# Reordering of the router tail in the MoE layer: expert counts, first expert's row index, and gate weights

A Trainium2 kernel in raw Bass, reviewed for correctness before it was run.

## The reference

~~~python
import jax
import jax.numpy as jnp
from jax import lax
import numpy as np
D_MODEL = 1024
BATCH = 1
SEQ = 128
DEPTH = 2
DEC_BATCH = 1
DEC_SEQ = 256
PAST_LEN = 128
GRID_W = 64
HEAD_DIM = 64
ROPE_BASE = 10000.0
QBLOCK = 128
A_HEADS = 8
A_KV_HEADS = 2
WINDOW = 128
B_HEADS = 8
B_DK = 64
B_DV = 64
RET_CHUNK = 128
C_HEADS = 16
NB_ROWS = 8
NB_COLS = 16
D_FF = 2816
N_EXPERTS = 8
TOP_K = 2
D_FF_EXPERT = 2816
N_EVEN = (DEPTH + 1) // 2
N_ODD = DEPTH // 2
EPS = 1e-6
NEG = -1e30
A_Q = A_HEADS * HEAD_DIM
A_KV = A_KV_HEADS * HEAD_DIM
B_QK = B_HEADS * B_DK
B_V = B_HEADS * B_DV
IN_EVEN = A_Q + 2 * A_KV + 2 * B_QK + 2 * B_V
MIX_EVEN = A_Q + B_V
C_W = C_HEADS * HEAD_DIM
kernel_name = 'hybrid_diffusion_prefix_step'
def _rmsnorm(x, g):
    xf = x.astype(jnp.float32)
    y = xf * lax.rsqrt(jnp.mean(xf * xf, axis=-1, keepdims=True) + EPS)
    return (y * g.astype(jnp.float32)).astype(x.dtype)
def _adaln(cvec, w, b):
    m = (jax.nn.silu(cvec) @ w + b).reshape(-1, 1, 6 * D_MODEL)
    return jnp.split(m, 6, axis=-1)
def _modulate(h, shift, scale):
    return h * (1 + scale) + shift
def _rotate_half(x, ang):
    f = ang.shape[-1]
    xf = x.astype(jnp.float32)
    x1, x2 = xf[..., :f], xf[..., f:]
    cos = jnp.cos(ang)[:, None, :]
    sin = jnp.sin(ang)[:, None, :]
    return jnp.concatenate([x1 * cos - x2 * sin, x1 * sin + x2 * cos], axis=-1).astype(x.dtype)
def _rope2d(x):
    T = x.shape[1]
    half = HEAD_DIM // 2
    nf = half // 2
    t = jnp.arange(T)
    row = (t // GRID_W).astype(jnp.float32)
    col = (t % GRID_W).astype(jnp.float32)
    inv = ROPE_BASE ** (-jnp.arange(nf, dtype=jnp.float32) / nf)
    return jnp.concatenate([_rotate_half(x[..., :half], row[:, None] * inv),
                            _rotate_half(x[..., half:], col[:, None] * inv)], axis=-1)
def _softmax_sink(s, sink):
    if sink is None:
        return jax.nn.softmax(s, axis=-1)
    col = jnp.broadcast_to(sink, s.shape[:-1] + (1,))
    return jax.nn.softmax(jnp.concatenate([col, s], axis=-1), axis=-1)[..., 1:]
def _context_attention(q, k, v, sink):
    B, L, H, d = q.shape
    G = k.shape[2]
    rep = H // G
    nb = L // QBLOCK
    qb = q.reshape(B, nb, QBLOCK, G, rep, d).transpose(1, 0, 2, 3, 4, 5)
    sink_b = None if sink is None else sink.astype(jnp.float32).reshape(1, G, rep, 1, 1)
    def block(qblk):
        s = jnp.einsum('bqgrd,bkgd->bgrqk', qblk, k, preferred_element_type=jnp.float32) * d ** -0.5
        p = _softmax_sink(s, sink_b)
        return jnp.einsum('bgrqk,bkgd->bqgrd', p.astype(v.dtype), v)
    o = lax.map(block, qb)
    return o.transpose(1, 0, 2, 3, 4, 5).reshape(B, L, H * d)
def _window_attention(q, k, v, ck, cv, sink):
    B, T, H, d = q.shape
    G = k.shape[2]
    rep = H // G
    nb = T // QBLOCK
    Lc = ck.shape[1]
    def band(x):
        xp = jnp.pad(x, ((0, 0), (QBLOCK, QBLOCK), (0, 0), (0, 0))).reshape(B, nb + 2, QBLOCK, G, d)
        return jnp.concatenate([xp[:, :-2], xp[:, 1:-1], xp[:, 2:]], axis=2)
    kb, vb = band(k), band(v)
    qb = q.reshape(B, nb, QBLOCK, G, rep, d)
    scale = d ** -0.5
    s_loc = jnp.einsum('bnqgrd,bnkgd->bngrqk', qb, kb, preferred_element_type=jnp.float32) * scale
    s_ctx = jnp.einsum('bnqgrd,bkgd->bngrqk', qb, ck, preferred_element_type=jnp.float32) * scale
    n = jnp.arange(nb)[:, None, None]
    qpos = n * QBLOCK + jnp.arange(QBLOCK)[None, :, None]
    kpos = n * QBLOCK - QBLOCK + jnp.arange(3 * QBLOCK)[None, None, :]
    mask = (jnp.abs(kpos - qpos) <= WINDOW) & (kpos >= 0) & (kpos < T)
    s_loc = jnp.where(mask[None, :, None, None], s_loc, NEG)
    sink_b = sink.astype(jnp.float32).reshape(1, 1, G, rep, 1, 1)
    p = _softmax_sink(jnp.concatenate([s_ctx, s_loc], axis=-1), sink_b).astype(v.dtype)
    o = (jnp.einsum('bngrqk,bkgd->bnqgrd', p[..., :Lc], cv)
         + jnp.einsum('bngrqk,bnkgd->bnqgrd', p[..., Lc:], vb))
    return o.reshape(B, T, H * d)
def _retention_scan(q, k, v, log_g, s0):
    B, H, T, dk = q.shape
    dv = v.shape[-1]
    C = RET_CHUNK
    n = T // C
    idx = jnp.arange(C, dtype=jnp.float32)
    lg = log_g[:, None]
    q_dec = jnp.exp(lg * (idx + 1.0))[:, :, None]
    k_dec = jnp.exp(lg * (C - 1.0 - idx))[:, :, None]
    diff = idx[:, None] - idx[None, :]
    dmask = jnp.where(diff >= 0, jnp.exp(log_g[:, None, None] * jnp.maximum(diff, 0.0)), 0.0)
    chunk_dec = jnp.exp(log_g * C)[:, None, None]
    def chunks(x):
        return x.reshape(B, H, n, C, x.shape[-1]).transpose(2, 0, 1, 3, 4)
    def step(S, inp):
        qc, kc, vc = inp
        att = jnp.einsum('bhqd,bhkd->bhqk', qc, kc) * dmask
        o = jnp.einsum('bhqk,bhkv->bhqv', att, vc) + jnp.einsum('bhqd,bhdv->bhqv', qc * q_dec, S)
        S = S * chunk_dec + jnp.einsum('bhkd,bhkv->bhdv', kc * k_dec, vc)
        return S, o
    S, o = lax.scan(step, s0, (chunks(q), chunks(k), chunks(v)))
    return o.transpose(1, 2, 0, 3, 4).reshape(B, H, T, dv), S
def _retention_branch(qr, kr, vr, gr, lg_f, lg_b, s0f, s0b):
    B, L, _ = qr.shape
    def heads(x, dh):
        return x.reshape(B, L, B_HEADS, dh).transpose(0, 2, 1, 3).astype(jnp.float32)
    q = heads(qr, B_DK)
    k = heads(kr, B_DK) * B_DK ** -0.5
    v = heads(vr, B_DV)
    lf = jax.nn.log_sigmoid(lg_f.astype(jnp.float32))
    lb = jax.nn.log_sigmoid(lg_b.astype(jnp.float32))
    of, sf = _retention_scan(q, k, v, lf, s0f.astype(jnp.float32))
    ob, sb = _retention_scan(q[:, :, ::-1], k[:, :, ::-1], v[:, :, ::-1], lb, s0b.astype(jnp.float32))
    o = of + ob[:, :, ::-1]
    mu = jnp.mean(o, axis=-1, keepdims=True)
    var = jnp.mean(jnp.square(o - mu), axis=-1, keepdims=True)
    o = (o - mu) * lax.rsqrt(var + EPS)
    o = o.transpose(0, 2, 1, 3).reshape(B, L, B_V).astype(gr.dtype)
    return jax.nn.silu(gr) * o, sf.astype(qr.dtype), sb.astype(qr.dtype)
def _even_project(h, w_in):
    B, L, _ = h.shape
    sizes = [A_Q, A_KV, A_KV, B_QK, B_QK, B_V, B_V]
    offs = [int(o) for o in np.cumsum(sizes)[:-1]]
    qa, ka, va, qr, kr, vr, gr = jnp.split(h @ w_in, offs, axis=-1)
    qa = qa.reshape(B, L, A_HEADS, HEAD_DIM)
    ka = ka.reshape(B, L, A_KV_HEADS, HEAD_DIM)
    va = va.reshape(B, L, A_KV_HEADS, HEAD_DIM)
    return qa, ka, va, qr, kr, vr, gr
def _even_mixer_context(h, w_in, w_out, sink, lg_f, lg_b):
    B = h.shape[0]
    qa, ka, va, qr, kr, vr, gr = _even_project(h, w_in)
    oa = _context_attention(qa, ka, va, sink)
    zero = jnp.zeros((B, B_HEADS, B_DK, B_DV), jnp.float32)
    orr, sf, sb = _retention_branch(qr, kr, vr, gr, lg_f, lg_b, zero, zero)
    out = jnp.concatenate([oa, orr], axis=-1) @ w_out
    return out, ka, va, sf, sb
def _even_mixer_latent(h, ck, cv, s0f, s0b, w_in, w_out, sink, lg_f, lg_b):
    qa, ka, va, qr, kr, vr, gr = _even_project(h, w_in)
    oa = _window_attention(_rope2d(qa), _rope2d(ka), va, ck, cv, sink)
    orr, _, _ = _retention_branch(qr, kr, vr, gr, lg_f, lg_b, s0f, s0b)
    return jnp.concatenate([oa, orr], axis=-1) @ w_out
def _odd_project(h, w_qkv):
    B, L, _ = h.shape
    q, k, v = jnp.split(h @ w_qkv, 3, axis=-1)
    shp = (B, L, C_HEADS, HEAD_DIM)
    return q.reshape(shp), k.reshape(shp), v.reshape(shp)
def _odd_mixer_context(h, w_qkv, w_out):
    q, k, v = _odd_project(h, w_qkv)
    return _context_attention(q, k, v, None) @ w_out, k, v
def _neighborhood_attention(q, k, v, ck, cv, rpb):
    B, T, H, d = q.shape
    R = T // GRID_W
    WR = min(NB_ROWS, R)
    Lc = ck.shape[1]
    r = jnp.arange(R)
    krow = jnp.clip(r - WR // 2, 0, R - WR)[:, None] + jnp.arange(WR)[None, :]
    cq = jnp.arange(GRID_W)
    cstart = jnp.clip(cq - NB_COLS // 2, 0, GRID_W - NB_COLS)
    col_ok = (cq[None, :] >= cstart[:, None]) & (cq[None, :] < cstart[:, None] + NB_COLS)
    qg = q.reshape(B, R, GRID_W, H, d)
    kg = k.reshape(B, R, GRID_W, H, d)[:, krow]
    vg = v.reshape(B, R, GRID_W, H, d)[:, krow]
    scale = d ** -0.5
    s_nb = jnp.einsum('brqhd,brjkhd->brhqjk', qg, kg, preferred_element_type=jnp.float32) * scale
    dr = krow - r[:, None] + NB_ROWS - 1
    dc = jnp.clip(cq[None, :] - cq[:, None], 1 - NB_COLS, NB_COLS - 1) + NB_COLS - 1
    bias = rpb.astype(jnp.float32)[:, dr[:, None, :, None], dc[None, :, None, :]]
    s_nb = s_nb + bias.transpose(1, 0, 2, 3, 4)[None]
    s_nb = jnp.where(col_ok[:, None, :], s_nb, NEG).reshape(B, R, H, GRID_W, WR * GRID_W)
    s_ctx = jnp.einsum('brqhd,bkhd->brhqk', qg, ck, preferred_element_type=jnp.float32) * scale
    p = jax.nn.softmax(jnp.concatenate([s_ctx, s_nb], axis=-1), axis=-1).astype(v.dtype)
    p_nb = p[..., Lc:].reshape(B, R, H, GRID_W, WR, GRID_W)
    o = (jnp.einsum('brhqk,bkhd->brqhd', p[..., :Lc], cv)
         + jnp.einsum('brhqjk,brjkhd->brqhd', p_nb, vg))
    return o.reshape(B, T, H * d)
def _odd_mixer_latent(h, ck, cv, w_qkv, w_out, rpb):
    q, k, v = _odd_project(h, w_qkv)
    return _neighborhood_attention(q, k, v, ck, cv, rpb) @ w_out
def _swiglu(h, w_gu, w_down):
    g, u = jnp.split(h @ w_gu, 2, axis=-1)
    return (jax.nn.silu(g) * u) @ w_down
def _moe(h, w_router, w_gu, w_down):
    logits = jnp.einsum('bld,de->ble', h, w_router, preferred_element_type=jnp.float32)
    top_v, top_i = lax.top_k(logits, TOP_K)
    gates = jax.nn.softmax(top_v, axis=-1)
    comb = jnp.sum(jax.nn.one_hot(top_i, N_EXPERTS, dtype=jnp.float32) * gates[..., None], axis=-2)
    comb = comb.astype(h.dtype)
    out = jnp.zeros_like(h)
    for e in range(N_EXPERTS):
        out = out + comb[..., e:e + 1] * _swiglu(h, w_gu[e], w_down[e])
    return out
def setup_inputs(seed: int = 0) -> dict:
    key = jax.random.key(seed)
    ks = jax.random.split(key, 32)
    def nrm(i, shape, scale):
        return jax.random.normal(ks[i], shape, jnp.float32) * scale
    D = D_MODEL
    base = jnp.asarray(np.log(2.0 ** (5 + np.arange(B_HEADS)) - 1.0), jnp.float32)
    return {
        'x_prompt': nrm(0, (BATCH, SEQ, D), 1.0),
        'x_sample': nrm(1, (DEC_BATCH, DEC_SEQ, D), 1.0),
        'cache_a_k': nrm(2, (DEC_BATCH, N_EVEN, PAST_LEN, A_KV_HEADS, HEAD_DIM), 1.0),
        'cache_a_v': nrm(3, (DEC_BATCH, N_EVEN, PAST_LEN, A_KV_HEADS, HEAD_DIM), 1.0),
        'state_ret_fwd': nrm(4, (DEC_BATCH, N_EVEN, B_HEADS, B_DK, B_DV), 1.0),
        'state_ret_bwd': nrm(5, (DEC_BATCH, N_EVEN, B_HEADS, B_DK, B_DV), 1.0),
        'cache_c_k': nrm(6, (DEC_BATCH, N_ODD, PAST_LEN, C_HEADS, HEAD_DIM), 1.0),
        'cache_c_v': nrm(7, (DEC_BATCH, N_ODD, PAST_LEN, C_HEADS, HEAD_DIM), 1.0),
        'c': nrm(8, (DEC_BATCH, D), 1.0),
        'c_ctx': nrm(9, (D,), 1.0),
        'mod_w': nrm(10, (DEPTH, D, 6 * D), D ** -0.5),
        'mod_b': nrm(11, (DEPTH, 6 * D), 0.02),
        'norm1_g': 1.0 + nrm(12, (DEPTH, D), 0.02),
        'norm2_g': 1.0 + nrm(13, (DEPTH, D), 0.02),
        'final_g': 1.0 + nrm(14, (D,), 0.02),
        'ev_w_in': nrm(15, (N_EVEN, D, IN_EVEN), D ** -0.5),
        'ev_w_out': nrm(16, (N_EVEN, MIX_EVEN, D), MIX_EVEN ** -0.5),
        'ev_sink': nrm(17, (N_EVEN, A_HEADS), 0.5),
        'ev_ret_logit_fwd': base + nrm(18, (N_EVEN, B_HEADS), 0.1),
        'ev_ret_logit_bwd': base + nrm(19, (N_EVEN, B_HEADS), 0.1),
        'ev_ffn_w_gu': nrm(20, (N_EVEN, D, 2 * D_FF), D ** -0.5),
        'ev_ffn_w_down': nrm(21, (N_EVEN, D_FF, D), D_FF ** -0.5),
        'od_w_qkv': nrm(22, (N_ODD, D, 3 * C_W), D ** -0.5),
        'od_w_out': nrm(23, (N_ODD, C_W, D), C_W ** -0.5),
        'od_rpb': nrm(24, (N_ODD, C_HEADS, 2 * NB_ROWS - 1, 2 * NB_COLS - 1), 0.1),
        'od_w_router': nrm(25, (N_ODD, D, N_EXPERTS), D ** -0.5),
        'od_moe_w_gu': nrm(26, (N_ODD, N_EXPERTS, D, 2 * D_FF_EXPERT), D ** -0.5),
        'od_moe_w_down': nrm(27, (N_ODD, N_EXPERTS, D_FF_EXPERT, D), D_FF_EXPERT ** -0.5),
    }
def reference(x_prompt, x_sample, cache_a_k, cache_a_v, state_ret_fwd, state_ret_bwd, cache_c_k, cache_c_v,
              c, c_ctx, mod_w, mod_b, norm1_g, norm2_g, final_g, ev_w_in, ev_w_out, ev_sink,
              ev_ret_logit_fwd, ev_ret_logit_bwd, ev_ffn_w_gu, ev_ffn_w_down, od_w_qkv, od_w_out, od_rpb,
              od_w_router, od_moe_w_gu, od_moe_w_down):
    xp, xs = x_prompt, x_sample
    a_k, a_v, r_f, r_b, c_k, c_v = [], [], [], [], [], []
    for i in range(DEPTH):
        j = i // 2
        mp = _adaln(c_ctx, mod_w[i], mod_b[i])
        ms = _adaln(c, mod_w[i], mod_b[i])
        hp = _modulate(_rmsnorm(xp, norm1_g[i]), mp[0], mp[1])
        hs = _modulate(_rmsnorm(xs, norm1_g[i]), ms[0], ms[1])
        if i % 2 == 0:
            op, ka, va, sf, sb = _even_mixer_context(hp, ev_w_in[j], ev_w_out[j], ev_sink[j],
                                                     ev_ret_logit_fwd[j], ev_ret_logit_bwd[j])
            os_ = _even_mixer_latent(hs, cache_a_k[:, j], cache_a_v[:, j], state_ret_fwd[:, j],
                                     state_ret_bwd[:, j], ev_w_in[j], ev_w_out[j], ev_sink[j],
                                     ev_ret_logit_fwd[j], ev_ret_logit_bwd[j])
            a_k.append(ka)
            a_v.append(va)
            r_f.append(sf)
            r_b.append(sb)
        else:
            op, kc, vc = _odd_mixer_context(hp, od_w_qkv[j], od_w_out[j])
            os_ = _odd_mixer_latent(hs, cache_c_k[:, j], cache_c_v[:, j], od_w_qkv[j], od_w_out[j], od_rpb[j])
            c_k.append(kc)
            c_v.append(vc)
        xp = xp + mp[2] * op
        xs = xs + ms[2] * os_
        hp = _modulate(_rmsnorm(xp, norm2_g[i]), mp[3], mp[4])
        hs = _modulate(_rmsnorm(xs, norm2_g[i]), ms[3], ms[4])
        if i % 2 == 0:
            fp = _swiglu(hp, ev_ffn_w_gu[j], ev_ffn_w_down[j])
            fs = _swiglu(hs, ev_ffn_w_gu[j], ev_ffn_w_down[j])
        else:
            fp = _moe(hp, od_w_router[j], od_moe_w_gu[j], od_moe_w_down[j])
            fs = _moe(hs, od_w_router[j], od_moe_w_gu[j], od_moe_w_down[j])
        xp = xp + mp[5] * fp
        xs = xs + ms[5] * fs
    y_prompt = _rmsnorm(xp, final_g)
    y_sample = _rmsnorm(xs, final_g)
    new_a_k = jnp.stack(a_k, axis=1)
    new_a_v = jnp.stack(a_v, axis=1)
    new_ret_fwd = jnp.stack(r_f, axis=1)
    new_ret_bwd = jnp.stack(r_b, axis=1)
    new_c_k = jnp.stack(c_k, axis=1)
    new_c_v = jnp.stack(c_v, axis=1)
    return (y_prompt, y_sample, new_a_k, new_a_v, new_ret_fwd, new_ret_bwd, new_c_k, new_c_v)
_drawn_inputs = setup_inputs
def setup_inputs(seed=0):
    import zlib
    import numpy as np
    out = dict(_drawn_inputs(seed))
    spreads = {}
    factors = {'final_g': 7.888, 'ev_sink': 8.0, 'od_rpb': 3.055}
    for name, (base, spread) in spreads.items():
        noise = np.random.default_rng([zlib.crc32(name.encode()), seed]).standard_normal(out[name].shape)
        drawn = base * np.exp(spread * noise) if base else spread * noise
        out[name] = jnp.asarray(drawn.astype(out[name].dtype))
    for name, factor in factors.items():
        out[name] = (out[name] * factor).astype(out[name].dtype)
    return out
~~~

## The kernel before

This version passed the check below.

Parts that the change does not touch are left out, as marked.

~~~python
from contextlib import ExitStack
import numpy as np
import concourse.bass as bass
from concourse import mybir
F32 = mybir.dt.float32
F32R = mybir.dt.float32r
I32 = mybir.dt.int32
U32 = mybir.dt.uint32
ALU = mybir.AluOpType
ACT = mybir.ActivationFunctionType
AX = mybir.AxisListType.X
P = 128
D = 1024
KD = D // P
T = 3
DH = 64
GRID_W = 64
A_HEADS, A_KV_HEADS, B_HEADS, C_HEADS = 8, 2, 8, 16
A_Q, A_KV, B_W = A_HEADS * DH, A_KV_HEADS * DH, B_HEADS * DH
NB_ROWS, NB_COLS = 8, 16
C_W = C_HEADS * DH
IN_EVEN = A_Q + 2 * A_KV + 4 * B_W
O_QA, O_KA, O_VA = 0, A_Q, A_Q + A_KV
O_QR = O_VA + A_KV
O_KR, O_VR, O_GR = O_QR + B_W, O_QR + 2 * B_W, O_QR + 3 * B_W
FF = 2816
E = 8
EPS = 1e-6
NEG = -1e30
SCALE = DH ** -0.5
RAW = 6
HL = 3
BLK = 1024
SB = 4
FS = 512
NS = -(-FF // FS)
FF_PH = []
# ... lines 38 to 42 left out
GB = FF_PH[-1][2] + FF_PH[-1][3]
DB = FF // P
EB = GB + DB
RM = 11
OV = 32
CAP = P + OV
XT = 2
FAR = 1 << 20
MODS, MOD_PER, MOD_FROM = 12, 2, 4
IN_COLUMNS = [0, 1, 3, 4, 6, 7, 9, 10]
IN_ROWS = [_q for _q in range(MODS) if _q not in IN_COLUMNS]
IN_BLOCKS = IN_EVEN * KD // BLK
B_OUT0 = IN_BLOCKS
B_FFN = B_OUT0 + 2 * SB
B_QKV = B_FFN + EB
B_OUT1 = B_QKV + 6 * SB
B_MOE = B_OUT1 + 2 * SB
MOD_AFTER = {}
for _j in range(2 * KD, 6 * KD):
    MOD_AFTER.setdefault(MOD_FROM + (_j - 2 * KD) // MOD_PER, []).append(_j)
SEQ = [("m", _j) for _j in range(2 * KD)] + [("w", _b) for _b in range(HL)]
# ... lines 64 to 70 left out
POS = {_x: _p for _p, _x in enumerate(SEQ)}
assert len(POS) == MODS * KD + B_MOE
MOD_IN_ATT = {3 + _i: 7 * KD + _i for _i in range(2 * KD)}
assert EB % RM == 0 and T * P - CAP <= XT * P
assert IN_EVEN % 512 == 256 and EB % RAW == 0 and EB % HL == 0
PADW = 127
DR = 7
GATE_AT = 3
CONSTS = {}
_at = 0
for _name, _n in (("ident", P), ("ones", P), ("before", P), ("slots", CAP), ("experts", E), ("orow", E), ("tok", T), ("sel", 6 * P),
                  ("ropec", 2 * DH), ("ropes", 2 * DH), ("mask0", 2 * 3 * P), ("ahead", P), ("behind", P),
                  ("is_ahead", P), ("is_behind", P), ("decay_at", 2 * P), ("kcol", 2), ("cmask", GRID_W)):
    CONSTS[_name] = (_at, _n)
    _at += _n
NCONST = _at
def constants():
# ... lines 88 to 92 left out
    put("ident", np.eye(P))
    put("ones", np.ones((P, P)))
    put("before", i[:, None] < i[None, :])
    put("slots", np.tile(np.arange(CAP), (P, 1)))
    put("experts", np.tile(np.arange(E), (P, 1)))
    put("tok", (np.arange(T)[None, :] * P + i[:, None]) - FAR)
    put("orow", np.tile(np.arange(E) * OV - P - FAR, (P, 1)))
# ... lines 100 to 120 left out
    put("decay_at", np.tile(np.concatenate([i + 1, P - i]), (P, 1)))
# ... lines 122 to 128 left out
def build(nc, a, outs):
# ... lines 130 to 133 left out
    mods = nc.dram_tensor("mods_scratch", [MODS, P, 2 * P], F32).ap()
    over = nc.dram_tensor("over_scratch", [E * OV, D], F32).ap()
    rows = nc.dram_tensor("rows_scratch", [T * P, D], F32).ap()
    padded = nc.dram_tensor("rpb_scratch", [C_HEADS * DR, PADW], F32).ap()
    with ExitStack() as ctx:
        def sem(name):
            return ctx.enter_context(nc.semaphore(name))
# ... lines 141 to 149 left out
        first = ctx.enter_context(nc.sbuf_tensor("first", [P, 16], F32))
# ... lines 151 to 169 left out
        posm = sb("posm", [P, T, E + 1])
        counts = sb("counts", [1, E + 1], I32)
        gk = sb("gk", [P, 2, T])
        orow = sb("orow", [P, 2, T], U32)
# ... lines 174 to 213 left out
        m2 = sb("m2", [P, T, E])
        msk = sb("msk", [P, T, E])
        rt = sb("rt", [P, 8, T])
        om = sb("om", [P, 2, T, E])
# ... lines 218 to 257 left out
        SS = sb("SS", [P, 2, 4, DH])
# ... lines 259 to 278 left out
        cm = sb("cm", [P, GRID_W])
        assert max(ff_top, top0, top[0], moe_top) <= nc.sbuf_usable_end, (ff_top, top0, top[0], nc.sbuf_usable_end)
        ps = ctx.enter_context(nc.psum_tensor("ps", [P, 8, 512], F32))
        def cst(name):
            o, n = CONSTS[name]
            base = CONSTS["ropec"][0]
            return keep[:, o:o + n] if o < base else more[:, o - base:o - base + n]
        ident = cst("ident")
        w_loaded = [sem(f"w_loaded{i}") for i in range(RAW)]
        hi_done = sem("hi_done")
# ... lines 289 to 414 left out
        pos_ps = sem("pos_ps")
        routed = sem("routed")
        acc_z = sem("acc_z")
        oh_v = sem("oh_v")
# ... lines 419 to 491 left out
        IN_CH = chunks(range(IN_BLOCKS), IN_EVEN)
        QKV_CH = chunks(range(B_QKV, B_OUT1), 3 * C_W)
        OUT_CH = [chunks(range(B_OUT0, B_FFN), D), chunks(range(B_OUT1, B_MOE), D)]
        def mod_bank(q):
            return 6 + q % 2 if q < 6 else 4 if q < 9 else 6
        MOD_DONE = {b: js[-1] // KD for b, js in MOD_AFTER.items() if js[-1] % KD == KD - 1}
        TURN_LO = [0, 8, 14, 22, 30, 36, 44]
        TURN_HI = [0, 16, 22, 38, 54, 60, 76]
        TURN_OF = (0, 2, 3, 5)
        X_BANK = ((2, 0, 1), (3, 4, 5))
        X_ORDER = [(0, 0), (0, 1), (1, 0), (1, 1), (2, 0), (3, 0), (2, 1), (3, 1)] + \
                  [(k, c) for k in range(4, KD) for c in range(2)]
        X_TILE0 = 1 + X_ORDER.index((3, 0))
        X_READY = [1 + max(X_ORDER.index((k, c)) for c in range(2)) for k in range(KD)]
# ... lines 506 to 510 left out
        BEFORE = [sum(p % RAW == s for p in range(len(SEQ))) * 16 for s in range(RAW)]
        G_END = {ph[2] + ph[3]: ph[0] for ph in FF_PH if ph[1] == 0}
        U_END = {ph[2] + ph[3]: ph[0] for ph in FF_PH if ph[1] == 1}
        TURN = {ph[2] + ph[3] - 1: ph[0] - 1 for ph in FF_PH if ph[1] == 0 and ph[0]}
# ... lines 515 to 518 left out
        WIDTH = {ph[0]: ph[5] for ph in FF_PH}
        Y_LAST = 1
        SCATTER = {b: i for i, b in enumerate((4, 6, 8, 13, 15, 17))}
        OVER_AT = 1
        OH_TURN = GB + 1
        ONE_HOT = GB + 2
        INDEX = GB + 5
        GATHER = {GB + 13: 0, GB + 15: 1}
        GROUPS = {n: min(4, n // P) for n in WIDTH.values()}
        GN_ROOT = 12
        GM_DONE = [0, T * len(IN_CH)]
# ... lines 530 to 576 left out
        def _(pool):
# ... lines 578 to 587 left out
            pool.dma_start(x[:, 1:3, :], tiles_of(x_sample[0])).then_inc(x_in, 16)
            o1 = CONSTS["ones"][0]
            pool.wait_ge(mr_z, 1)
            for q in range(3):
# ... lines 592 to 625 left out
            def norm_mods(n):
                rows_of = [(64, 3 * n + 2)]
                if n == 1:
                    rows_of += [(66, 2)]
                pool.wait_ge(mod_out, 16 * (1 + max(IN_ROWS.index(q) for _, q in rows_of)))
                for row, q in rows_of:
                    pool.dma_start(mrow[row:row + 2, :].rearrange("p (j n) -> p j n", j=4),
# ... lines 633 to 709 left out
            pool.wait_ge(yo_out, 64 * E)
            pool.wait_ge(routed, 2)
            for c in range(2):
                for t in range(T):
# ... lines 714 to 722 left out
        def _(pe):
# ... lines 724 to 857 left out
            def attention(lay):
# ... lines 859 to 907 left out
                N = 6 * npair
# ... lines 909 to 1036 left out
            def index():
                for w, c in ((P, 0), (OV, 1)):
                    for m in range(T):
                        mm = nc.tensor.matmul(ps[0:w, 6, c:c + 1], oh[:, m, P * c:P * c + w], cst("tok")[:, m:m + 1],
                                              start=(m == 0), stop=(m == T - 1))
                return mm
# ... lines 1043 to 1064 left out
            def scatter_last(e, i, within=True):
# ... lines 1066 to 1069 left out
                if isinstance(e, int) or i > 1:
                    pe.wait_ge(sc_v, e * 6 + max(i - 1, 0))
                scatter(i // 2, i % 2).then_inc(sc_ps, 1)
            def expert(e, more):
# ... lines 1074 to 1212 left out
            turn_columns((0, 1), ((6, 0), (7, 0)))
            dense(IN_CH, 0, turn=0)
            retention()
            pe.wait_ge(rope_done, 2)
            pe.wait_ge(kdup_v, 4)
            pe.wait_ge(kv_in, 64)
            attention(0)
            pe.wait_ge(at_done, 12)
            pe.wait_ge(mod_ev, 9)
            turn_columns((3, 4, 6, 7), ((6, 0), (6, 2 * P), (7, 0), (7, 2 * P)))
            turn_in(1, lambda t, k: proj0[:, t, P * k:P * (k + 1)] if k < 4 else
                    proj0[:, t, O_QR + P * (k - 4):O_QR + P * (k - 3)], lambda t: pe.wait_ge(mix_done, t + 1))
            pe.wait_ge(tin_lo, TURN_LO[2])
            dense(OUT_CH[0], None, after=gate_first)
            mod_all(9)
            turn_x(1)
            feed(T, B_FFN, 2)
            mod_all(10)
            turn_x(2)
            dense(QKV_CH, GM_DONE[1], 4, lambda: prep(1, 0),
                  lambda b: gate_early(2) if b == B_QKV + GATE_AT - 1 else None, turn=3)
            pe.wait_ge(gm_ev, GM_DONE[1] + T * len(QKV_CH) - 4)
            attention(1)
            pe.wait_ge(at_done, 36)
            turn_columns((9, 10), ((7, 0), (7, 2 * P)))
            turn_in(4, lambda t, k: proj1[:, t, P * k:P * (k + 1)], lambda t: None)
            mod_all(11)
            pe.wait_ge(tin_lo, TURN_LO[5])
            dense(OUT_CH[1], None)
            turn_x(3)
            pe.wait_ge(wr_v, 2)
            for k in range(KD):
                pe.wait_ge(tin_lo, TURN_LO[5] + k + 1)
                mm = mm3(ps[0:E, 6, 0:T * P], wr_hi[:, k, :], wr_lo[:, k, :], hT_hi[:, k, :], hT_lo[:, k, :],
                         k == 0, k == KD - 1)
            mm.then_inc(lo_ps, 1)
            pe.wait_ge(tin_hi, TURN_HI[6])
            rows_back(0)
            pe.wait_ge(lgt_v, 1)
            for t in range(T):
                mm = nc.tensor.transpose(ps[:, 7, t * E:(t + 1) * E], lgT[:, t * P:(t + 1) * P], ident[0:E, 0:E])
            mm.then_inc(lo_ps, 1)
            for t in range(1, T):
                rows_back(t)
            pe.wait_ge(rt_v, 2)
            pe.wait_ge(back_ev, T)
            for t in range(T):
                for m in range(t + 1):
                    mm = nc.tensor.matmul(ps[:, 3 + t, 0:E], cst("before") if m == t else cst("ones"), msk[:, m, :],
                                          start=(m == 0), stop=(m == t))
            for m in range(T):
                mm = nc.tensor.matmul(ps[:, 6, 0:E], cst("ones"), msk[:, m, :], start=(m == 0), stop=(m == T - 1))
            mm.then_inc(pos_ps, 1)
            pe.wait_ge(routed, 1)
            pe.wait_ge(oh_v, 1)
            index().then_inc(gi_ps, 1)
            gate_early(3, 2)
            pe.wait_ge(gi_v, 1)
            pe.wait_ge(hg_in, 16)
            for half in range(2):
                gather(half).then_inc(ga_ps, 1)
            pe.wait_ge(gate_ev, 5)
            with nc.Fori(0, E, engines=(mybir.EngineType.PE,), hint_back_edge=True) as e:
                n_tok = pe.value_load(counts[0:1, bass.ds(e, 1)], min_val=0, max_val=T * P)
                with pe.If(n_tok < P + 1):
                    expert(e, False)
                with pe.Else():
                    expert(e, True)
            for i in range(6):
                scatter_last(E, i, within=False)
            pe.wait_ge(sc_v, E * 6 + 6)
            most = pe.value_load(counts[0:1, E:E + 1], min_val=0, max_val=T * P)
            with pe.If(most < CAP + 1):
                pe.nop()
            with pe.Else():
                with pe.Fori(0, E) as e:
                    pe.wait_ge(x_scv, e * (6 * XT) + 1)
                    pe.sem_inc(x_go, 1)
                    n_tok = pe.value_load(counts[0:1, bass.ds(e, 1)], min_val=0, max_val=T * P)
                    with pe.If(n_tok < CAP + 1):
                        for s, n in ((x_ga, 2), (x_ot, 1), (x_pe, EB), (x_ft, NS), (x_sc, 6)):
                            pe.sem_inc(s, XT * n)
                    with pe.Else():
                        with pe.Fori(0, XT) as p:
                            extra(e, p)
                    pe.nop()
        @block.scalar
        def _(act):
            chain = Chain(act, ach)
            def norm_stats(n):
                nc.scalar.activation(st[:, 16 + n:17 + n], first[:, 5:6], ACT.Sqrt)
                for t in range(T):
                    if n == 0 and t == 0:
                        act.wait_ge(x_in, 32)
                    elif n in (1, 2, 3):
                        act.wait_ge(x_upd, 6 * n - 4 + 2 * t if n == 2 else 6 * n - 2 + t)
                    elif n == 4:
                        act.wait_ge(x_upd, 18 + t + 1)
                    nc.scalar.activation(h[:, t, :], x[:, t, :], ACT.Square, accum_out=st[:, t:t + 1]).then_inc(nsq, 1)
                act.wait_ge(nms, n + 1)
                nc.scalar.activation(st[:, 6:9], st[:, 3:6], ACT.Sqrt).then_inc(nsd, 1)
            def split_rows(n):
                act.wait_ge(keep_in, 64)
                act.wait_ge(m_in, (112, 144, 176)[n - 1])
                nc.scalar.activation(sel_r[:, :], cst("sel"), ACT.Copy)
                nc.scalar.activation(mr_hi[:, :], mrow[:, :], ACT.Copy).then_inc(mr_h, 1)
            def turn_in(n):
                for t in range(T):
# ... lines 1321 to 1377 left out
            def tables(c):
# ... lines 1379 to 1384 left out
                if 1 <= c <= 2:
                    for hd in range(4 * (c - 1), 4 * c):
                        nc.scalar.activation(dm[:, hd, :], cst("ahead"), ACT.Exp, scale=logd[:, 1, hd:hd + 1])
                        nc.scalar.activation(dm2[:, hd, :], cst("behind"), ACT.Exp, scale=logd[:, 2, hd:hd + 1])
                if c == 2:
                    nc.scalar.activation(cdec[:, :, :], logd[:, 0, :].rearrange("p (a b) -> p a b", a=2), ACT.Exp,
                                         scale=float(P))
                    nc.scalar.activation(kdec[:, :, :], kdec[:, :, :], ACT.Exp).then_inc(tb_a, 1)
                if c == 3:
                    for d in range(2):
                        for i in range(4):
                            ins = nc.scalar.activation(dq[:, d, i, :], cst("decay_at")[:, d * P:(d + 1) * P], ACT.Exp,
                                                       scale=logd[:, 0, 4 * d + i:4 * d + i + 1])
                    ins.then_inc(tb_a, 1)
# ... lines 1399 to 1408 left out
            def attention(lay):
# ... lines 1410 to 1426 left out
                N = 6 * npair
# ... lines 1428 to 1613 left out
            while ahead_moe[0] < HL:
                moe_hi(act, ahead_moe[0])
                ahead_moe[0] += 1
            act.wait_ge(routed, 1)
            gate_early(3, 2)
            for half in range(2):
# ... lines 1620 to 1623 left out
            take_y(E)
            most = act.value_load(counts[0:1, E:E + 1], min_val=0, max_val=T * P)
            with act.If(most < CAP + 1):
                act.nop()
            with act.Else():
                with act.Fori(0, E) as e:
                    act.wait_ge(x_scv, e * (6 * XT) + 1)
                    act.sem_inc(x_go, 1)
                    n_tok = act.value_load(counts[0:1, bass.ds(e, 1)], min_val=0, max_val=T * P)
                    with act.If(n_tok < CAP + 1):
                        for s, n in ((x_ghi, 2), (x_otv, 1), (x_hi, EB), (x_sg, NS), (x_fhi, NS), (x_yhi, 1)):
# ... lines 1635 to 1644 left out
        def _(dve):
# ... lines 1646 to 1716 left out
            def tables(c):
                if c == 0:
                    dve.wait_ge(lg_in, 160)
                    dve.wait_ge(kv_in, 64)
                    nc.vector.scalar_tensor_tensor(out=lgt[:, :, :], in0=lg[:, :, :], scalar=-1.0, in1=lg[:, :, :],
                                                   op0=ALU.mult, op1=ALU.max).then_inc(tb_v, 1)
                    chain(nc.vector.tensor_scalar(logd[:, :, :], lg[:, :, :], 0.0, None, ALU.min))
                if c == 1:
                    dve.wait_ge(tb_a, 1)
                    chain(nc.vector.tensor_tensor(logd[:, :, :], logd[:, :, :], lgt[:, :, :], ALU.subtract))
                    for d in range(2):
                        ins = nc.vector.tensor_scalar(kdec[:, d, :], logd[:, 1 + d, :], cst("kcol")[:, d:d + 1], None,
                                                      ALU.mult)
                    ins.then_inc(tb_v, 1)
# ... lines 1731 to 1746 left out
            def both_decays(h0, h1):
                def over_heads(name):
                    return cst(name).unsqueeze(1).to_broadcast([P, h1 - h0, P])
                chain(nc.vector.tensor_tensor(dm[:, h0:h1, :], dm[:, h0:h1, :], over_heads("is_ahead"), ALU.mult))
                chain(nc.vector.tensor_tensor(dm2[:, h0:h1, :], dm2[:, h0:h1, :], over_heads("is_behind"), ALU.mult))
                chain(nc.vector.tensor_tensor(dm[:, h0:h1, :], dm[:, h0:h1, :], dm2[:, h0:h1, :], ALU.add))
            def rotary(t):
                dve.wait_ge(gm_ev, 2 * T)
                nh = (A_Q + A_KV) // DH
                v = proj0[:, t, 0:nh * DH].rearrange("p (n d) -> p n d", d=DH)
                cos = cst("ropec").rearrange("p (t d) -> p t d", t=2)[:, t - 1].unsqueeze(1).to_broadcast([P, nh, DH])
                chain(nc.vector.tensor_tensor(rot[:, 0, :].rearrange("p (n d) -> p n d", d=DH), v, cos, ALU.mult))
                v4 = proj0[:, t, 0:nh * DH].rearrange("p (n a b) -> p n a b", a=4, b=DH // 4)
                r4 = rot[:, 1, :].rearrange("p (n a b) -> p n a b", a=4, b=DH // 4)
                s4 = cst("ropes").rearrange("p (t a b) -> p t a b", t=2, a=4)[:, t - 1]
                for q in range(2):
                    sn = s4[:, q::2, :].unsqueeze(1).to_broadcast([P, nh, 2, DH // 4])
# ... lines 1764 to 1772 left out
            def attention(lay):
                npair, u0, m0 = (4, 0, 0) if lay == 0 else (8, 24, 12)
                proj = proj0 if lay == 0 else proj1
                def scaled(n):
# ... lines 1777 to 1785 left out
                    else:
                        if lay == 1 and t == 1 and u == 0:
                            dve.wait_ge(bm_ok, i + 1)
                        mask = cst("mask0").rearrange("p (t n) -> p t n", t=2)[:, t - 1] if lay == 0 else \
                            bm[:, i % 2, t - 1, u, :]
                        nc.vector.scalar_tensor_tensor(out=s_sc[:, g % 2, :], in0=ps[:, g % 2, 0:w], scalar=SCALE,
                                                       in1=mask, op0=ALU.mult, op1=ALU.add).then_inc(at_sc, 1)
                    dve.wait_ge(at_sc, g + 1)
                    ins = nc.vector.reduce_max(a_neg[:, m % 3, u:u + 1], s_sc[:, g % 2, 0:w], AX, negate=True)
                    if lay == 0:
                        chain(ins)
# ... lines 1797 to 1817 left out
                N = 6 * npair
# ... lines 1819 to 1827 left out
            def retention():
# ... lines 1829 to 1859 left out
                for t in range(T):
                    chain(nc.vector.tensor_reduce(gst[:, 0, t, :], heads(ps[:, 5 + t, :]), AX, ALU.add))
                    chain(nc.vector.tensor_scalar(gst[:, 0, t, :], gst[:, 0, t, :], 1.0 / DH, None, ALU.mult))
                    mean = gst[:, 0, t, :].unsqueeze(2).to_broadcast([P, 8, DH])
# ... lines 1864 to 1866 left out
            def group_norm(n):
# ... lines 1868 to 1871 left out
                elif n < 2 * T:
                    dve.wait_ge(gn_q, n - T + 1)
                    nc.vector.tensor_reduce(gst[:, 1, n - T, :], heads(gn2[:, n - T, :]), AX, ALU.add).then_inc(gn_q, 1)
                elif n == 2 * T:
                    dve.wait_ge(gn_q, 2 * T)
# ... lines 1877 to 1908 left out
            def one_hot(e):
                for m in range(T):
                    ins = nc.vector.tensor_scalar(oh[:, m, :], cst("slots"), posm[:, m, e:e + 1], None, ALU.is_equal)
                ins.then_inc(oh_v, 1)
            def row_index(e):
                if e:
                    dve.wait_ge(hgo_in, 16 * e)
# ... lines 1916 to 1933 left out
            def expert(e):
# ... lines 1935 to 1938 left out
                for b in range(EB):
# ... lines 1940 to 1960 left out
                    if b == INDEX:
                        row_index(e + 1)
                    if b in GATHER:
                        gathered(GATHER[b], e * 2 + 3 + GATHER[b])
                conv((e + 1) * EB + HL)
            def extra(e, p):
# ... lines 1967 to 1969 left out
                for m in range(T):
                    ins = nc.vector.tensor_scalar(oh[:, m, 0:P], cst("slots")[:, 0:P], xpos[:, m:m + 1], None, ALU.is_equal)
                ins.then_inc(x_oh, 1)
                dve.wait_ge(x_oh, at(1, 1))
                nc.vector.tensor_scalar(xpos[:, :], xpos[:, :], -1.0 * P, None, ALU.add).then_inc(x_xp, 1)
                def conv(b):
                    dve.wait_ge(x_hi, at(EB, b + 1))
                    nc.vector.tensor_tensor(wlo[:, b % HL, :], rawb[:, b % RAW, :], whi[:, b % HL, :].bitcast(F32),
                                            ALU.subtract).then_inc(x_lo, 1)
                for half in range(2):
                    dve.wait_ge(x_ghi, at(2, half + 1))
                    sl = (slice(None), slice(4 * half, 4 * half + 4), slice(None))
                    nc.vector.tensor_tensor(eT_lo[sl], ps[:, 6 + half, :].rearrange("p (k n) -> p k n", n=P),
                                            eT_hi[sl].bitcast(F32), ALU.subtract).then_inc(x_glo, 1)
                for s, g, j0, nb, o, n in FF_PH:
                    for b in range(j0, j0 + nb):
                        conv(b)
                    if g:
                        dve.wait_ge(x_pe, at(EB, j0 + nb + HL))
                        dve.wait_ge(x_sg, at(NS, s + 1))
                        nc.vector.tensor_tensor(eg[:, 0:n], eg[:, 0:n], ps[:, 1, 0:n], ALU.mult).then_inc(x_gu, 1)
                        dve.wait_ge(x_fhi, at(NS, s + 1))
                        nc.vector.tensor_tensor(eF_lo[:, 4 * s:4 * s + n // P, :],
                                                ps[:, 6, 0:n].rearrange("p (c m) -> p c m", m=P),
                                                eF_hi[:, 4 * s:4 * s + n // P, :].bitcast(F32), ALU.subtract).then_inc(x_flo, 1)
                for b in range(GB, EB):
                    conv(b)
                dve.wait_ge(x_yhi, at(1, 1))
                nc.vector.tensor_tensor(y_lo_t[:, :], ps[:, 4:6, :].rearrange("p a n -> p (a n)"),
                                        y_hi_t[:, :].bitcast(F32), ALU.subtract).then_inc(x_ylo, 1)
                for i in range(6):
                    m, half = i // 2, i % 2
                    cols = slice(512 * half, 512 * (half + 1))
                    dve.wait_ge(x_sc, at(6, i + 1))
                    nc.vector.scalar_tensor_tensor(out=acc[:, m, cols], in0=ps[:, 6 + half, :],
                                                   scalar=comb[:, m, bass.ds(e + 1, 1)], in1=acc[:, m, cols],
                                                   op0=ALU.mult, op1=ALU.add).then_inc(x_scv, 1)
            def route():
                dve.wait_ge(lo_ps, 1)
                nc.vector.tensor_copy(lgT[:, :], ps[0:E, 6, 0:T * P]).then_inc(lgt_v, 1)
                dve.wait_ge(lo_ps, 2)
                chain(nc.vector.tensor_copy(logits[:, :, :], ps[:, 7, 0:T * E].rearrange("p (t e) -> p t e", e=E)))
                for t in range(T):
                    chain(nc.vector.max(best[:, t, :], logits[:, t, :]))
                    chain(nc.vector.max_index(best_i[:, t, :], best[:, t, :], logits[:, t, :]))
                chain(nc.vector.tensor_copy(best_f[:, :, :], best_i[:, :, :]))
                nc.vector.tensor_tensor(rt[:, 0, :], best[:, :, 1], best[:, :, 0], ALU.subtract).then_inc(rt_v, 1)
                for t in range(T):
                    chain(nc.vector.tensor_scalar(m1[:, t, :], cst("experts"), best_f[:, t, 0:1], None, ALU.is_equal))
                    chain(nc.vector.tensor_scalar(m2[:, t, :], cst("experts"), best_f[:, t, 1:2], None, ALU.is_equal))
                nc.vector.tensor_tensor(msk[:, :, :], m1[:, :, :], m2[:, :, :], ALU.add).then_inc(rt_v, 1)
                dve.wait_ge(pos_ps, 1)
                dve.wait_ge(rt_v, 2)
                for t in range(T):
                    chain(nc.vector.scalar_tensor_tensor(out=posm[:, t, 0:E], in0=ps[:, 3 + t, 0:E], scalar=1.0,
                                                         in1=msk[:, t, :], op0=ALU.add, op1=ALU.mult))
                chain(nc.vector.tensor_scalar(posm[:, :, :], posm[:, :, :], -1.0, None, ALU.add))
            def weigh():
                chain(nc.vector.tensor_copy(counts[:, 0:E], ps[0:1, 6, 0:E]))
                chain(nc.vector.tensor_reduce(counts[:, E:E + 1], ps[0:1, 6, 0:E], AX, ALU.max))
                chain(nc.vector.memset(ohT[:, :].bitcast(F32), 0.0))
                nc.vector.memset(first[:, 1:2], 0.0).then_inc(routed, 1)
                dve.wait_ge(rt_a, 1)
                chain(nc.vector.tensor_scalar(rt[:, 2, :], rt[:, 1, :], 1.0, None, ALU.add))
                chain(nc.vector.reciprocal(rt[:, 3, :], rt[:, 2, :]))
                chain(nc.vector.tensor_tensor(rt[:, 4, :], rt[:, 1, :], rt[:, 3, :], ALU.mult))
                chain(nc.vector.tensor_copy(om[:, 0, :, :], m1[:, :, :]))
                chain(nc.vector.tensor_copy(om[:, 1, :, :], m2[:, :, :]))
                for t in range(T):
                    chain(nc.vector.tensor_scalar(m1[:, t, :], m1[:, t, :], rt[:, 3, t:t + 1], None, ALU.mult))
                    chain(nc.vector.scalar_tensor_tensor(out=comb[:, t, 1:], in0=m2[:, t, :], scalar=rt[:, 4, t:t + 1],
                                                         in1=m1[:, t, :], op0=ALU.mult, op1=ALU.add))
                nc.vector.memset(comb[:, :, 0:1], 0.0)
            def over_rows():
                pos = posm[:, :, 0:E]
                orow_of = cst("orow").unsqueeze(1).to_broadcast([P, T, E])
                chain(nc.vector.tensor_scalar(ow[:, :, :], pos, P - 0.5, None, ALU.is_gt))
                chain(nc.vector.scalar_tensor_tensor(out=ow[:, :, :], in0=pos, scalar=CAP - 0.5, in1=ow[:, :, :],
                                                     op0=ALU.is_lt, op1=ALU.mult))
                for c in range(2):
                    chain(nc.vector.tensor_tensor(om[:, c, :, :], om[:, c, :, :], ow[:, :, :], ALU.mult))
                    chain(nc.vector.tensor_reduce(orf[:, c, :], om[:, c, :, :], AX, ALU.add))
                    chain(nc.vector.tensor_tensor(gk[:, c, :], rt[:, 3 + c, :], orf[:, c, :], ALU.mult))
                chain(nc.vector.tensor_tensor(ow[:, :, :], pos, orow_of, ALU.add))
                for c in range(2):
                    chain(nc.vector.tensor_tensor(om[:, c, :, :], om[:, c, :, :], ow[:, :, :], ALU.mult))
                    chain(nc.vector.tensor_reduce(orf[:, c, :], om[:, c, :, :], AX, ALU.add))
                nc.vector.tensor_scalar(orow[:, :, :], orf[:, :, :], 1.0 * FAR, None, ALU.add).then_inc(routed, 1)
            nc.vector.memset(mrow[:, :], 0.0).then_inc(mr_z, 1)
            nc.vector.memset(first[:, 0:1], 0.0).then_inc(lo_done, RAW)
            nc.vector.memset(first[:, 1:2], 0.0).then_inc(pe_used, HL)
            nc.vector.memset(first[:, 4:5], 0.0).then_inc(yo_ev, 1)
            nc.vector.memset(first[:, 9:10], 0.0).then_inc(m_free, RM)
            nc.vector.memset(first[:, 6:7], 0.0).then_inc(x_lo, RAW)
            nc.vector.memset(first[:, 8:9], 0.0).then_inc(x_scv, 1)
            nc.vector.memset(first[:, 7:8], 0.0).then_inc(x_pe, HL)
            chain(nc.vector.memset(first[:, 5:6], 1.0))
            nc.vector.memset(csz[:, :, :], 0.0).then_inc(cs_zero, 1)
            dve.wait_ge(col_ps, 1)
            chain(nc.vector.tensor_copy(bT[:, :], ps[:, 5, 0:P]))
            for q in (1, 4, 7, 10):
                ins = nc.vector.tensor_scalar(bT[:, KD * q:KD * (q + 1)], bT[:, KD * q:KD * (q + 1)], 1.0, None, ALU.add)
            ins.then_inc(col_v, 1)
            scaled_rows(0)
            ahead = Ahead(dve, conv_lo, 0)
            dve.wait_ge(col_ps, 2)
            dve.wait_ge(col_v, 1)
            condition(0, ((6, 0), (7, 0)))
            ahead.to(1)
            columns(0, lambda k: ahead.to({1: 2, 4: 3}.get(k, 0)))
            dense(IN_CH, tables, limit=B_OUT0)
            retention()
            attention(0)
            turn_in(1)
            dve.wait_ge(col_ps, 3)
            condition(1, ((6, 0), (6, 2 * P)))
            condition(2, ((7, 0), (7, 2 * P)))
            split_rows(1)
            dve.wait_ge(mod_out, 16 * 3)
            dense(OUT_CH[0], n=0)
            scaled_rows(1)
            columns(2)
            dve.wait_ge(stored, 16 * 6)
            feed(T, lambda end: ahead.to(min(B_FFN + end, B_MOE)))
            split_rows(2)
            ahead.to(B_QKV + HL - 1)
            dve.wait_ge(gate_ev, 3)
            for t in range(T):
                for half in range(2):
                    dve.wait_ge(pe_used, B_FFN + EB + HL)
                    add_to_x(t, slice(512 * half, 512 * (half + 1)), ps[:, 2 * t + half, :])
            ahead.to(B_QKV + HL)
            scaled_rows(2)
            columns(3)
            dense(QKV_CH, hold=True)
            attention(1)
            turn_in(4)
            dve.wait_ge(col_ps, 4)
            condition(3, ((7, 0), (7, 2 * P)))
            split_rows(3)
            dve.wait_ge(mod_out, 16 * len(IN_ROWS))
            dense(OUT_CH[1], n=2)
            nc.vector.memset(posm[:, :, E:], 0.0)
            dve.wait_ge(wr_v, 1)
            nc.vector.tensor_tensor(wr_lo[:, :, :], wr[:, :, :], wr_hi[:, :, :].bitcast(F32), ALU.subtract).then_inc(wr_v, 1)
            scaled_rows(3)
            columns(5)
            route()
            one_hot(0)
            weigh()
            row_index(0)
            ahead_moe = [0]
            while ahead_moe[0] < HL:
                moe_lo(dve, ahead_moe[0])
                ahead_moe[0] += 1
            for half in range(2):
                gathered(half, half + 1)
            over_rows()
            dve.wait_ge(acc_z, 1)
            for e in range(E):
                expert(e)
            split_y(E)
            for i in range(6):
                scattered(E, i)
            most = dve.value_load(counts[0:1, E:E + 1], min_val=0, max_val=T * P)
            with dve.If(most < CAP + 1):
                dve.nop()
            with dve.Else():
                with dve.Fori(0, E) as e:
                    dve.wait_ge(x_go, e * 2 + 2)
                    n_tok = dve.value_load(counts[0:1, bass.ds(e, 1)], min_val=0, max_val=T * P)
                    with dve.If(n_tok < CAP + 1):
                        for s, n in ((x_oh, 1), (x_xp, 1), (x_glo, 2), (x_lo, EB), (x_gu, NS), (x_flo, NS), (x_ylo, 1), (x_scv, 6)):
                            dve.sem_inc(s, XT * n)
                        dve.sem_inc(x_xp, 1)
                    with dve.Else():
                        nc.vector.tensor_scalar(xpos[:, :], posm[:, :, bass.ds(e, 1)].rearrange("p t o -> p (t o)"), -1.0 * CAP,
                                                None, ALU.add).then_inc(x_xp, 1)
                        with dve.Fori(0, XT) as p:
                            extra(e, p)
                    dve.nop()
            dve.wait_ge(gate_ev, 5)
            dve.wait_ge(sc_v, E * 6 + 6)
            dve.wait_ge(oy_in, 16 * 6)
            for t in range(T):
                for c in range(2):
                    chain(nc.vector.scalar_tensor_tensor(out=acc[:, t, :], in0=oy[:, c, t, :], scalar=gk[:, c, t:t + 1],
                                                         in1=acc[:, t, :], op0=ALU.mult, op1=ALU.add))
                chain(nc.vector.tensor_tensor(acc[:, t, :], acc[:, t, :], gate[:, min(t, 1), :], ALU.mult))
                nc.vector.tensor_tensor(x[:, t, :], x[:, t, :], acc[:, t, :], ALU.add).then_inc(x_upd, 1)
            last_norm()
_INS = ['x_prompt', 'x_sample', 'cache_a_k', 'cache_a_v', 'state_ret_fwd', 'state_ret_bwd', 'cache_c_k',
        'cache_c_v', 'c', 'c_ctx', 'mod_w', 'mod_b', 'norm1_g', 'norm2_g', 'final_g', 'ev_w_in', 'ev_w_out',
        'ev_sink', 'ev_ret_logit_fwd', 'ev_ret_logit_bwd', 'ev_ffn_w_gu', 'ev_ffn_w_down', 'od_w_qkv',
        'od_w_out', 'od_rpb', 'od_w_router', 'od_moe_w_gu', 'od_moe_w_down']
_OUTS = [(1, 128, 1024), (1, 256, 1024), (1, 1, 128, 2, 64), (1, 1, 128, 2, 64), (1, 1, 8, 64, 64),
         (1, 1, 8, 64, 64), (1, 1, 128, 16, 64), (1, 1, 128, 16, 64)]
def kernel(**inputs):
    import concourse.bacc as _bacc
    from concourse.bass_utils import run_bass_kernel_spmd as _run
    nc = _bacc.Bacc("TRN2", target_bir_lowering=False, num_devices=1)
    arrays, args = {}, []
# ... lines 2172 to 2175 left out
    for name, a in arrays.items():
        args.append(nc.dram_tensor(name, a.shape, mybir.dt.from_np(a.dtype), kind="ExternalInput").ap())
    outs = [nc.dram_tensor(f"out_{i}", shape, F32, kind="ExternalOutput").ap() for i, shape in enumerate(_OUTS)]
# ... lines 2179 to 2182 left out
~~~

## The change

The change shortens the path from the routing decision to the first expert's gather. The per-expert counts move to columns `P:P+E` of PSUM bank 6, away from the columns that `index()` writes, so the tensor engine can compute expert 0's row index as soon as the one-hot matrix is ready. On the vector engine `weigh()` is split: `count()` publishes the counts, `row_index(0)` follows at once, and the softmax gate arithmetic runs afterwards, while the gather is in flight.

~~~diff
--- before.py
+++ after.py
@@ -1260,13 +1260,13 @@
                 for m in range(t + 1):
                     mm = nc.tensor.matmul(ps[:, 3 + t, 0:E], cst("before") if m == t else cst("ones"), msk[:, m, :],
                                           start=(m == 0), stop=(m == t))
             for m in range(T):
-                mm = nc.tensor.matmul(ps[:, 6, 0:E], cst("ones"), msk[:, m, :], start=(m == 0), stop=(m == T - 1))
+                mm = nc.tensor.matmul(ps[:, 6, P:P + E], cst("ones"), msk[:, m, :], start=(m == 0), stop=(m == T - 1))
             mm.then_inc(pos_ps, 1)
-            pe.wait_ge(routed, 1)
             pe.wait_ge(oh_v, 1)
             index().then_inc(gi_ps, 1)
+            pe.wait_ge(routed, 1)
             gate_early(3, 2)
             pe.wait_ge(gi_v, 1)
             pe.wait_ge(hg_in, 16)
             for half in range(2):
@@ -2023,13 +2023,14 @@
                 for t in range(T):
                     chain(nc.vector.scalar_tensor_tensor(out=posm[:, t, 0:E], in0=ps[:, 3 + t, 0:E], scalar=1.0,
                                                          in1=msk[:, t, :], op0=ALU.add, op1=ALU.mult))
                 chain(nc.vector.tensor_scalar(posm[:, :, :], posm[:, :, :], -1.0, None, ALU.add))
-            def weigh():
-                chain(nc.vector.tensor_copy(counts[:, 0:E], ps[0:1, 6, 0:E]))
-                chain(nc.vector.tensor_reduce(counts[:, E:E + 1], ps[0:1, 6, 0:E], AX, ALU.max))
+            def count():
+                chain(nc.vector.tensor_copy(counts[:, 0:E], ps[0:1, 6, P:P + E]))
+                chain(nc.vector.tensor_reduce(counts[:, E:E + 1], ps[0:1, 6, P:P + E], AX, ALU.max))
                 chain(nc.vector.memset(ohT[:, :].bitcast(F32), 0.0))
                 nc.vector.memset(first[:, 1:2], 0.0).then_inc(routed, 1)
+            def weigh():
                 dve.wait_ge(rt_a, 1)
                 chain(nc.vector.tensor_scalar(rt[:, 2, :], rt[:, 1, :], 1.0, None, ALU.add))
                 chain(nc.vector.reciprocal(rt[:, 3, :], rt[:, 2, :]))
                 chain(nc.vector.tensor_tensor(rt[:, 4, :], rt[:, 1, :], rt[:, 3, :], ALU.mult))
@@ -2115,10 +2116,11 @@
             scaled_rows(3)
             columns(5)
             route()
             one_hot(0)
+            count()
+            row_index(0)
             weigh()
-            row_index(0)
             ahead_moe = [0]
             while ahead_moe[0] < HL:
                 moe_lo(dve, ahead_moe[0])
                 ahead_moe[0] += 1
~~~

## The check

The check is the build for the chip, then a run in the instruction-level simulator with its race detector on. The run must end, and the outputs must be finite and agree with the reference within bounds. The ways it can end:

A. it passes
B. a data race: two accesses to the same memory (SBUF, PSUM or DRAM) that nothing orders, a PSUM bank conflict among them
C. a semaphore race: a wait that different increments can meet, or an increment or clear that is not ordered with a wait and can change what the wait sees
D. deadlock or hang: instructions wait on each other for ever, whether the build finds the cycle, the simulator stops, or the run times out
E. NaN or inf turns up in an output or on the way
F. wrong values: finite, but they differ from the reference by more than the check allows
G. a read of memory that was never written or still holds another tile's data, or an access out of bounds
H. the build refuses the kernel: no space, an operand or instruction that the hardware rules do not allow, or a check of the builder such as low-precision accumulation
I. the chip stops the program with an error

## The review, before the run

**PSUM bank 6, the counts against the index (least trusted).**
- The tensor engine writes the counts to `ps[:, 6, P:P + E]` and signals `mm.then_inc(pos_ps, 1)`.
- It then passes `pe.wait_ge(oh_v, 1)` and runs `index()`. That writes `ps[0:w, 6, c:c + 1]`, on partitions 0..127 for c = 0 and 0..31 for c = 1.
- The vector engine runs `one_hot(0)`, whose last instruction raises `oh_v`. Only then does `count()` read `ps[0:1, 6, P:P + E]` twice, with `tensor_copy` and `tensor_reduce`.
- So `oh_v` reaches 1 before either read has begun. `routed` rises after both reads, but `pe.wait_ge(routed, 1)` now stands behind `index()`.
- `pos_ps` orders the count matmul before the reads. Nothing orders the reads before the six index matmuls.

Before the change, `routed` was waited on ahead of `index()` and closed exactly this pair.

The new columns 128..135 do not overlap columns 0 and 1, so no bytes are lost. A matmul with `start` clears written bits over the bank, not data, so the counts would survive. A PSUM bank is nevertheless one memory per partition. The Trainium skill's page "PSUM — Partial Sum Buffer" says that a tensor-engine write and a vector-engine access in one bank and one 32-partition quadrant collide even at disjoint columns. It says this raises an error rather than a stall.

Both parties touch partition 0 of bank 6, which is quadrant 0. The overlap in time is likely: the same `oh_v` increment releases the matmuls, and the two reads are the next vector instructions. The rest of the visible code separates concurrent users by whole banks, for example `ps[:, g % 2, 0:w]` in attention and bank 7 for the logit transposes.

**Count matmul against earlier users of bank 6.** The logits filled `ps[0:E, 6, 0:T*P]`, which includes columns 128..135. `lgT` is copied out before `lgt_v`, and the tensor engine waits for `lgt_v` and `rt_v` before the counts. Safe.

**Position sums.** `ps[:, 3 + t, 0:E]` is read after `pos_ps`, and `posm` is finished before `one_hot(0)`. `index()` does not touch banks 3 to 5. Safe.

**One-hot matrix.** `oh` is written before `oh_v`, and `index()` waits for 1. Safe.

**Row index.** `gi_ps` still rises once after `index()`, and `row_index(0)` still comes after `one_hot(0)`. It shows no use of `rt`, `comb` or `om`, so moving `weigh()` behind it breaks no visible dependency.

**`routed`.** It still receives one increment in `count()` and one in `over_rows()`. The waits for 1 on the tensor and scalar engines and for 2 on the pool engine keep their meaning. `counts` is written before the first increment, and the tensor engine passes that wait before `value_load`.

**`ohT`.** The memset keeps its place before `routed`.

**Gate weights.** `weigh()` still waits for `rt_a`. It stands before `over_rows()`, which reads `rt[:, 3 + c, :]`, and before the expert loop, which uses `comb`.

**Deadlock.** `index()` needs only `oh_v`, `row_index(0)` needs `gi_ps`, and `weigh()` needs the scalar engine's `rt_a`. No cycle is visible.

**Shapes and numerics.** `P:P+E` lies inside the 512-column bank and the sums are the same. A column mix-up would need writer and reader to disagree, and both use `P:P + E`.

The remaining doubt is whether the race detector judges PSUM by bank or by bytes. By bytes the version would pass.

A 0.14, B 0.79, C 0.02, D 0.01, E 0.005, F 0.015, G 0.01, H 0.005, I 0.005.

Forecast: B.

## The result

The version failed with a data race.

~~~text
PsumBankConflict: PSUM bank conflict (core 0): PE WRITE(ps) and the earlier DVE READ(ps) both use PSUM bank 6, partitions 0-31, and nothing orders them: the earlier instruction is DVE instruction #694 and engine PE is only synchronized with DVE instructions through #693. Two engines may not access one 2048-byte PSUM bank within the same 32-partition quadrant at the same time, reads included and whether or not their bytes overlap (here partitions 0-0 on DVE and 0-127 on PE): the bank is one single-ported RAM per partition and the hardware does not arbitrate. On trn2 the NEFF runs to completion and NRT reports TRAINIUM_NC_ERROR_TYPE_PSUM_COLLISION (NRT_EXEC_COMPLETED_WITH_ERR, code 1004), a colliding read can return corrupted data and a colliding Activation or DVE write is mostly dropped; measured for every pairing of a PE write, an Activation read or write and a DVE read or write in one block, clean across quadrants and across banks. Order the two with a semaphore wait, or put them on different banks. (neuron-cc's scheduler fences such pairs, in a pass concourse does not run; Tile serializes the accesses to each PSUM bank.)
Prior Instruction I-14460 : DVE TensorCopy out=[dt.int32@counts_68_set:[[9, 1], [1, 8]]] in=[dt.float32@ps_set+3200:[[4096, 1], [1, 8]]]  update:S[dch]++1
Current Instruction I-6023 :  PE Matmult wait:S[oh_v]>=1 out=[dt.float32@ps_set+3072:[[4096, 128], [1, 1]]] in=[dt.float32@keep_50_set+560:[[1331, 128], [1, 1]], dt.float32@oh_88_set:[[480, 128], [1, 128]]] start_tensor_calc=True stop_tensor_calc=False tile_size=(128, 128) tile_position=(0, 0) 
~~~

## The repair

A later version passed the same check. Against the failing version:

~~~diff
--- before.py
+++ after.py
@@ -1255,19 +1255,19 @@
             for t in range(1, T):
                 rows_back(t)
             pe.wait_ge(rt_v, 2)
             pe.wait_ge(back_ev, T)
             for t in range(T):
                 for m in range(t + 1):
                     mm = nc.tensor.matmul(ps[:, 3 + t, 0:E], cst("before") if m == t else cst("ones"), msk[:, m, :],
                                           start=(m == 0), stop=(m == t))
             for m in range(T):
-                mm = nc.tensor.matmul(ps[:, 6, P:P + E], cst("ones"), msk[:, m, :], start=(m == 0), stop=(m == T - 1))
+                mm = nc.tensor.matmul(ps[:, 7, 0:E], cst("ones"), msk[:, m, :], start=(m == 0), stop=(m == T - 1))
             mm.then_inc(pos_ps, 1)
             pe.wait_ge(oh_v, 1)
             index().then_inc(gi_ps, 1)
             pe.wait_ge(routed, 1)
             gate_early(3, 2)
             pe.wait_ge(gi_v, 1)
             pe.wait_ge(hg_in, 16)
             for half in range(2):
                 gather(half).then_inc(ga_ps, 1)
@@ -2019,20 +2019,20 @@
                     chain(nc.vector.tensor_scalar(m2[:, t, :], cst("experts"), best_f[:, t, 1:2], None, ALU.is_equal))
                 nc.vector.tensor_tensor(msk[:, :, :], m1[:, :, :], m2[:, :, :], ALU.add).then_inc(rt_v, 1)
                 dve.wait_ge(pos_ps, 1)
                 dve.wait_ge(rt_v, 2)
                 for t in range(T):
                     chain(nc.vector.scalar_tensor_tensor(out=posm[:, t, 0:E], in0=ps[:, 3 + t, 0:E], scalar=1.0,
                                                          in1=msk[:, t, :], op0=ALU.add, op1=ALU.mult))
                 chain(nc.vector.tensor_scalar(posm[:, :, :], posm[:, :, :], -1.0, None, ALU.add))
             def count():
-                chain(nc.vector.tensor_copy(counts[:, 0:E], ps[0:1, 6, P:P + E]))
-                chain(nc.vector.tensor_reduce(counts[:, E:E + 1], ps[0:1, 6, P:P + E], AX, ALU.max))
+                chain(nc.vector.tensor_copy(counts[:, 0:E], ps[0:1, 7, 0:E]))
+                chain(nc.vector.tensor_reduce(counts[:, E:E + 1], ps[0:1, 7, 0:E], AX, ALU.max))
                 chain(nc.vector.memset(ohT[:, :].bitcast(F32), 0.0))
                 nc.vector.memset(first[:, 1:2], 0.0).then_inc(routed, 1)
             def weigh():
                 dve.wait_ge(rt_a, 1)
                 chain(nc.vector.tensor_scalar(rt[:, 2, :], rt[:, 1, :], 1.0, None, ALU.add))
                 chain(nc.vector.reciprocal(rt[:, 3, :], rt[:, 2, :]))
                 chain(nc.vector.tensor_tensor(rt[:, 4, :], rt[:, 1, :], rt[:, 3, :], ALU.mult))
                 chain(nc.vector.tensor_copy(om[:, 0, :, :], m1[:, :, :]))
                 chain(nc.vector.tensor_copy(om[:, 1, :, :], m2[:, :, :]))
~~~

## Which parts matter

Each of these was run through the same check:

- only the part of the repair at lines 1264 to 1264 (from `mm = nc.tensor.matmul(ps[:, 6, P:P + E], cst("ones"), msk[:, m, :], st`) of the failing version: failed with a data race, as before

## Why

**The fault.** Bank 6 has two users here that nothing orders. On the tensor engine, `index()` writes `ps[0:w, 6, c:c + 1]`. On the vector engine, `count()` reads `ps[0:1, 6, P:P + E]` twice, with a `tensor_copy` and a `tensor_reduce`.

The change moved `pe.wait_ge(routed, 1)` from before `index()` to after it. That leaves `pe.wait_ge(oh_v, 1)` as the last wait before the index matmuls. `oh_v` is raised by the last instruction of `one_hot(0)`, and `count()` is called directly after `one_hot(0)`. The semaphore that follows the reads, `routed`, is incremented by the `memset` at the end of `count()`, but the tensor engine now waits for it too late.

**How the message comes about.** One bank is 512 fp32 columns, so bank 6 starts at 6 × 512 = 3072.
- The earlier access is the `TensorCopy` from `ps_set+3200`. That is 3072 + 128, column `P`, into `counts`: the first read of `count()`.
- The later access is a `Matmult` into `ps_set+3072`, column 0, over 128 partitions, with start true and stop false. Its one-column operand is at `keep_50_set+560`. The constants before `tok` take 128 + 128 + 128 + 160 + 8 + 8 = 560 columns, so this is `cst("tok")` for m = 0. The instruction is the first matmul of `index()`, with c = 0 and m = 0.
- It carries `wait:S[oh_v]>=1`. The tensor engine is synchronized with the vector engine only through #693, and the copy is #694. This fits `oh_v` being raised one instruction before the copy.

The bytes do not meet, since columns 128..135 are disjoint from columns 0 and 1. The checker judges by bank and 32-partition quadrant, and both accesses include partition 0. The new columns `P:P + E` separate bytes but not the RAM behind them. The same reasoning leaves the `tensor_reduce` unordered too, although the message names only the copy.

**The repair.** The counts move to `ps[:, 7, 0:E]`, in the matmul and in both reads of `count()`. The wait order stays as in the failing version, so `index()` can still overlap `count()`, now in another bank. This cures the conflict rather than hiding it, because the two engines no longer share a bank at that point.

Bank 7 is available there. The transposed logits in `ps[:, 7, t * E:(t + 1) * E]` are copied out before either `rt_v` increment, and the tensor engine waits for `rt_v` to reach 2 before the count matmuls. Later tensor-engine work, `gate_early(3, 2)` and `gather(half)`, stands behind `pe.wait_ge(routed, 1)`, which follows both reads.

**Which lines decide.** The matmul line alone was run and failed with a data race, as before. With it alone the vector engine still reads bank 6, so moving the writer of the counts does not by itself remove the conflict. The two read lines take the reads of `count()` off bank 6. They need the matmul line so that the counts are where they are read. The read lines alone were not run; as far as the printed code shows, they would read the old logits in place of counts.

Restoring `pe.wait_ge(routed, 1)` before `index()` in the failing version would also order the pair, as the passing version did, at the cost of the overlap; not run. The split of `weigh()` and the earlier `row_index(0)` have no part in the fault: before the change, too, the same two reads came directly after `one_hot(0)`, at the start of `weigh()`.

**Not settled.** The bodies of `chain`, `rows_back`, `gather` and `row_index` are largely left out. The passing run stands in for a reading of them.

## On a chip

It would do harm on a chip whenever the two accesses overlap in time. The Trainium skill's page "PSUM — Partial Sum Buffer" says that a tensor-engine write and a vector-engine read in one bank and quadrant are not arbitrated, that the run ends with status 1004, and that colliding reads mostly return wrong data. The wrong data here would be `counts`, which the kernel loads to choose its branches; no chip run is shown, so how often the timing would overlap is unknown.

## The review in hindsight

The review was right in both letter and cause. The deciding step was to ask, of the moved wait, which pair it used to close: "`pos_ps` orders the count matmul before the reads. Nothing orders the reads before the six index matmuls." The second deciding step was to refuse the disjoint columns as a defence, and to check the quadrant as well: both parties touch partition 0 of bank 6.

One statement was weaker than it needed to be. "The remaining doubt is whether the race detector judges PSUM by bank or by bytes" left 0.14 on a pass, although ending B of the check names a PSUM bank conflict, and the skill page gives that hazard by bank and quadrant, reads included. The message confirms that rule in the same terms.

The remaining checks (`routed` counts, `oh`, `ohT`, the order of `weigh()` against `over_rows()`) agree with the repaired version, which keeps all of them and passes.

## What to carry to other kernels

When a wait is moved later on one engine, list every pair of accesses that it ordered and, for each, find another order (another wait, for example) or remove the conflict, as different banks do here. Moving data to other columns of the same PSUM bank does not replace a wait: two engines conflict by bank and 32-partition quadrant, reads included, even when the bytes are disjoint. To let them overlap, put the two users in different banks, move the write and every read together, and check that the new bank's earlier users, readers and writers, have finished and that its later users wait for the moved reads.
